# A change to a kernel

A Trainium2 kernel in raw Bass. Each change is traced through the code before it is run; then its result is given, and at the end why.

## The inputs

From the reference program:

~~~python
D_MODEL = 2048
BATCH = 1
SEQ = 256
DEPTH = 1
EPS = 1e-6
ROPE_THETA = 10000.0
Q_BLOCK = 128
MLA_HEADS = 8
MLA_Q_RANK = 768
MLA_KV_RANK = 512
MLA_NOPE = 128
MLA_ROPE = 64
MLA_V = 128
MLA_QK = MLA_NOPE + MLA_ROPE
DIFF_HEADS = 8
DIFF_HD = 64
DIFF_VD = 2 * DIFF_HD
PEER_HEADS = 8
PEER_NKEYS = 128
PEER_EXPERTS = PEER_NKEYS * PEER_NKEYS
PEER_QDIM = 256
PEER_HALF = PEER_QDIM // 2
PEER_TOPK = 16
PEER_CHUNK = 128
OFF_CQ = 0
OFF_CKV = OFF_CQ + MLA_Q_RANK
OFF_KR = OFF_CKV + MLA_KV_RANK
OFF_DQ = OFF_KR + MLA_ROPE
OFF_DK = OFF_DQ + DIFF_HEADS * 2 * DIFF_HD
OFF_DV = OFF_DK + DIFF_HEADS * 2 * DIFF_HD
OFF_GATE = OFF_DV + DIFF_HEADS * DIFF_VD
IN_COLS = OFF_GATE + 2 * D_MODEL
DEPTH_2 = 2
RET_HEADS = 4
RET_HEAD_DIM = D_MODEL // 2 // RET_HEADS
RET_WIDTH = RET_HEADS * RET_HEAD_DIM
CONV_WIDTH = D_MODEL - RET_WIDTH
CONV_K = 3
RET_CHUNK = 128
EVEN_IN = 4 * RET_WIDTH + 4 * CONV_WIDTH
ATTN_HEAD_DIM = 64
ATTN_Q_HEADS = D_MODEL // ATTN_HEAD_DIM
WINDOW = 128
def setup_inputs(seed=0):
    out = dict(first_inputs(seed))
    for name, value in second_inputs(seed + 1).items():
        if name != "x":
            out[name + "_2"] = value
    return out
def setup_inputs(seed=0):
    import zlib
    import numpy as np
    out = dict(_drawn_inputs(seed))
    spreads = {}
    factors = {'b_gate': 4.206,
     'g_cq': 5.305,
     'g_ckv': 3.95,
     'od_norm_w_2': 8.0,
     'od_q_norm_w_2': 8.0,
     'od_k_norm_w_2': 8.0,
     'od_sinks_2': 56.242}
    for name, (base, spread) in spreads.items():
        noise = np.random.default_rng([zlib.crc32(name.encode()), seed]).standard_normal(out[name].shape)
        drawn = base * np.exp(spread * noise) if base else spread * noise
        out[name] = __import__('jax').numpy.asarray(drawn.astype(out[name].dtype))
    for name, factor in factors.items():
        out[name] = (out[name] * factor).astype(out[name].dtype)
    return out
~~~

## The kernel

This version passes the check below. Parts that the changes do not touch are left out, as marked.

~~~python
from contextlib import ExitStack
import concourse.bass as bass
from concourse import mybir
import numpy as np
P = 128
T = 256
D = 2048
F32, F32R, U32 = mybir.dt.float32, mybir.dt.float32r, mybir.dt.uint32
ALU, ACT, AX = mybir.AluOpType, mybir.ActivationFunctionType, mybir.AxisListType
EPS = 1e-6
RAW_SLOTS = 4
DEEP_FROM = {4: 4, 5: 5, 6: 72, 7: 73}
DEEP_TILE = 33
SPLIT_SLOTS = 2
BLOCK = 1024
W = 512
# ... lines 17 to 27 left out
STREAM = [("w_narrow", 8), ("w_att", 64), ("w_gate", 64), ("w_uq", 9), ("w_ukv", 8), ("w_ob", 16), ("w_oa", 16),
          ("w_out", 32), ("w_qp", 32), ("w_u", 256), ("w_v", 256), ("w_ein", 128), ("w_eout", 32),
          ("w_oin", 72), ("w_oout", 32)]
FIRST = {}
# ... lines 32 to 36 left out
GEMMS = {"w_narrow": (1, 8), "w_att": (8, 8), "w_gate": (8, 8), "w_uq": (3, 3), "w_ukv": (4, 2), "w_oa": (4, 4),
         "w_ob": (4, 4), "w_out": (4, 8), "w_qp": (4, 8), "w_ein": (16, 8), "w_eout": (4, 8), "w_oin": (9, 8),
         "w_oout": (4, 8)}
N_EXPERT_TILES = 128
# ... lines 41 to 63 left out
def row_slots():
    last = {s: -1 for s in range(ROW_SLOTS)}
    slots, uses, before = [], [], []
    count = [0] * (ROW_SLOTS + len(ROW_FROM))
    for m in range(TAIL_PARTS):
        last.update({n: -1 for n, first in ROW_FROM.items() if first == m})
        s = min(last, key=lambda n: last[n])
        count[s] += 1
        slots.append(s)
        uses.append(count[s])
        before.append(last[s])
        last[s] = m
    return slots, uses, before
ROW_SLOT, ROW_USE, ROW_LAST = row_slots()
LEAD = 3
WARM = 6
# ... lines 80 to 85 stand in the diff
def raw_slots():
    last = {s: None for s in range(RAW_SLOTS)}
    order, slots, uses, before = None, [], [], []
    count = [0] * (RAW_SLOTS + len(DEEP_FROM))
    for g in range(N_BLOCKS):
        v = g - FIRST["w_v"]
        if v < 0:
            s = g % RAW_SLOTS
        elif v < 2 * N_EXPERT_TILES:
            last.update({n: None for n, first in DEEP_FROM.items() if first == v})
            s = min(last, key=lambda n: -1 if last[n] is None else last[n])
        else:
            order = order or sorted(range(RAW_SLOTS), key=lambda n: last[n])
            s = order[(g - FIRST["w_ein"]) % RAW_SLOTS]
# ... lines 100 to 110 left out
FIRST_CHUNK = {}
# ... lines 112 to 118 left out
    def next(self, k=1):
        self.n += k
        return self.n
def build(nc, a, out, x2_dram, gates_dram):
    with ExitStack() as ctx:
        def sb(name, cols, dt=F32):
            return ctx.enter_context(nc.sbuf_tensor(name, [P, cols], dt))
        def sem(name):
            return ctx.enter_context(nc.semaphore(name))
# ... lines 128 to 133 left out
        hi = [sb(f"hi{s}", BLOCK, F32R) for s in range(SPLIT_SLOTS)]
        lo = [sb(f"lo{s}", BLOCK, F32R) for s in range(SPLIT_SLOTS)]
# ... lines 136 to 142 left out
        xt_hi, xt_lo = xt[:, :, 0], xt[:, :, 1]
# ... lines 144 to 179 left out
        QM = at(82.5, 2, 1536)
# ... lines 181 to 184 left out
        O1 = at(115.5, 2, 1024)
        JUNK = at(115.5, 2048)
        COS, SIN = at(123.5, 2, 64), at(124, 2, 64)
# ... lines 188 to 192 left out
        QRO = at(16, 2, 512)
        S_1 = [at(16 + 1.625 * k, 386) for k in range(3)]
        PT_1 = [at(21 + 1.5 * k, 384) for k in range(2)]
        S_D = [at(82.5 + 1.625 * k, 386) for k in range(3)]
# ... lines 197 to 201 left out
        JUNK2 = at(94.5, 2, W)
        REP = at(17, 2, P)
        QPT = at(50.5, 16, T)
# ... lines 205 to 274 left out
        JUNK3 = at(52, 2, W)
        bank = [ctx.enter_context(nc.psum_tensor(f"bank{b}", [P, 512], F32)) for b in range(8)]
# ... lines 277 to 279 left out
        squared = sem("squared")
        x3_in = sem("x3_in")
        u_sum = sem("u_sum")
        raw_loaded = [sem(f"raw_loaded{s}") for s in range(RAW_SLOTS + len(DEEP_FROM))]
        hi_ready = sem("hi_ready")
        lo_ready = sem("lo_ready")
        block_used = sem("block_used")
        hi_used = sem("hi_used")
# ... lines 288 to 293 stand in the diff
        act_step = sem("act_step")
        norm_in = sem("norm_in")
        norm_root = sem("norm_root")
        tm_ready = sem("tm_ready")
        region_free = sem("region_free")
        act_in = sem("act_in")
        act_out = sem("act_out")
        x2_saved = sem("x2_saved")
# ... lines 302 to 350 left out
        def _(sp):
            def load(name, b, i, per):
                g = FIRST[name] + b
                width = a[name].shape[2]
                if i is None:
                    if RAW_LAST[g] is not None:
                        sp.wait_ge(lo_ready, 2 * (RAW_LAST[g] + 1))
                    src = a[name][b]
                else:
                    sp.wait_ge(lo_ready, i * (2 * per) + 2 * (RAW_LAST[g] + 1))
                    src = a[name][i * per + b]
                sp.dma_start(raw[RAW_SLOT[g]][:, 0:width], src).then_inc(raw_loaded[RAW_SLOT[g]], 16)
            def load_oin(b):
                g = FIRST["w_oin"] + b
                nb = GEMMS["w_oin"][1]
                sp.wait_ge(lo_ready, 2 * (RAW_LAST[g] + 1))
                sp.dma_start(raw[RAW_SLOT[g]][:, :], a["w_oin"][OIN_ORDER[b // nb] * nb + b % nb])\
                  .then_inc(raw_loaded[RAW_SLOT[g]], 16)
            def load_v(b, src):
                g = FIRST["w_v"] + b
                sp.wait_ge(lo_ready, 2 * (RAW_LAST[g] + 1))
                sp.dma_start(raw[RAW_SLOT[g]][:, :], a["w_v"][src]).then_inc(raw_loaded[RAW_SLOT[g]], 16)
            def load_eout(b):
                g = FIRST["w_eout"] + b
                nb = GEMMS["w_eout"][1]
                sp.wait_ge(lo_ready, 2 * (RAW_LAST[g] + 1))
                sp.dma_start(raw[RAW_SLOT[g]][:, :], a["w_eout"][b // nb * nb + (b + nb // 2) % nb])\
                  .then_inc(raw_loaded[RAW_SLOT[g]], 16)
            def load_x(q, part=0, parts=1):
                n = W // parts
                s = slice(q * W + part * n, q * W + part * n + n)
                sp.dma_start(X[:, :, s], a["x"].rearrange("(t p) d -> p t d", p=P)[:, :, s])\
                  .then_inc(x_in[4 if part else q], 16)
            def store(c):
                s = slice(c * W, c * W + W)
# ... lines 386 to 394 left out
            for name, n in STREAM:
# ... lines 396 to 403 left out
                if name == "w_v":
                    for b in range(n - 4):
# ... lines 406 to 409 left out
                        if b == DEEP_FROM[6]:
                            sp.wait_ge(block_used, 2 * (FIRST["w_v"] + 2 * DEEP_TILE))
# ... lines 412 to 436 left out
            sp.dma_start(out[0:P, 3 * W:4 * W], X3[:, 0, 3 * W:4 * W]).then_inc(out_saved, 16)
            sp.wait_ge(out_saved, 16 * 5)
        @block.gpsimd
        def _(gp):
# ... lines 441 to 457 left out
            gp.wait_ge(block_used, 2 * 12)
# ... lines 459 to 461 left out
            for c in range(12):
                gp.wait_ge(block_used, 2 * (24 + 6 * c))
# ... lines 464 to 486 left out
            def take_rows(m):
                i, part = divmod(m, 2)
                if m == ROW_FROM[3]:
                    gp.wait_ge(block_used, 2 * (FIRST["w_v"] + 2 * ROW_TILE))
# ... lines 491 to 500 left out
            def take_gates(n):
                if n == EARLY_GROUPS:
                    gp.wait_ge(block_used, 2 * FIRST["w_v"])
# ... lines 504 to 524 left out
            for m in range(ROW_SLOTS, TAIL_PARTS):
# ... lines 526 to 533 left out
                if m >= X2_FROM and m % 4 == 0 and n_x2 < 8:
                    c, t = divmod(n_x2, 2)
                    w = slice(c * W, c * W + W)
                    if n_x2 == 0:
                        gp.wait_ge(block_used, 2 * (FIRST["w_v"] + 2 * 54))
# ... lines 539 to 542 left out
            gp.wait_ge(block_used, 2 * FIRST["w_ein"])
            row("g_final", G_FINAL, 7)
            gp.wait_ge(x3_in, 8)
# ... lines 546 to 557 left out
        def mla_unit(h):
            return dict(qk=[(TT[:, h], TT[:, 12 + h]), (TT[:, 8 + h // 2], KR_HIGH if h % 2 else KR_LOW)],
                        v=[KV[:, t, h * 256 + 128:h * 256 + 256] for t in range(2)],
                        o=[O1[:, t, h * 128:h * 128 + 128] for t in range(2)], vd=128, sink=None,
                        norm=None)
        def diff_unit(u):
            h, rows = u // 2, slice(64 * (u % 2), 64 * (u % 2) + 64)
# ... lines 565 to 568 left out
        def swa_unit(h):
            g = h // (AH // AKV)
            rows = slice(64 * (h % 2), 64 * (h % 2) + 64)
# ... lines 572 to 575 left out
        ATT = [dict(units=[mla_unit(h) for h in range(H)], scale=MLA_SCALE, mask=CAUSAL, S=S_1, PT=PT_1,
# ... lines 577 to 588 left out
        TURNS = {
# ... lines 590 to 592 left out
            "mla": [[QM[:, t, h * 192:h * 192 + 128] for t in range(2)] for h in range(8)]
                   + [cols(QRO, k) for k in range(4)]
                   + [[KV[:, t, h * 256:h * 256 + 128] for t in range(2)] for h in range(8)] + [cols(KR2, 0)],
            "oa": [cols(O1, k) for k in range(8)],
# ... lines 597 to 613 left out
        def _(pe):
            turns = Count()
            ready = Count()
            def turn_pair(pair):
                n = turns.next()
# ... lines 619 to 621 left out
                for k, tile in enumerate(pair):
                    for t in range(2):
                        mm = pe.transpose(dst[:, k * T + t * P:k * T + t * P + P], tile[t], ident[:, :])
                mm.then_inc(turned, 1)
            def last_block(g, b, k, h_, l_):
                pe.wait_ge(hi_ready, 2 * b + 2)
                for t in range(2):
                    acc, s = bank[2 * (g % 2) + t][:, :], slice(t * P, t * P + P)
                    for kk in range(2):
                        w = slice(kk * W, kk * W + W)
                        pe.matmul(acc, xt_hi[:, k + kk, s], h_[:, w], start=False, stop=False)
                        pe.matmul(acc, xt_lo[:, k + kk, s], h_[:, w], start=False, stop=False)
                    pe.wait_ge(lo_ready, 2 * b + 2)
                    for kk in range(2):
                        mm = pe.matmul(acc, xt_hi[:, k + kk, s], l_[:, kk * W:kk * W + W], start=False, stop=kk == 1)
                    mm.then_inc(block_used, 1)
            def gemm_chunk(name, c, i, body, width=W, beside=None, slot=0, first_wait=None, feed=None):
                _, nb = GEMMS[name]
                g = FIRST_CHUNK[name] + c
                if i is not None:
                    pe.wait_ge(chunk_out, i * body + g - 1)
                elif g >= 2:
                    pe.wait_ge(chunk_out, g - 1)
                for q in range(nb):
# ... lines 646 to 652 stand in the diff
                        last_block(g, b, 2 * home(name, q), h_, l_)
                        continue
                    for kk in range(2):
                        there = 2 * b + kk + 1 if i is None else i * (2 * body * nb) + (2 * b + kk + 1)
                        k = 2 * home(name, q) + kk
                        s = slice(kk * width, kk * width + width)
                        first, last = q == 0 and kk == 0, q == nb - 1 and kk == 1
# ... lines 660 to 665 stand in the diff
                            pe.matmul(acc[t], xl[t], h_[:, s], start=False, stop=False)
                        pe.wait_ge(lo_ready, there)
                        for t in range(2):
                            mm = pe.matmul(acc[t], xh[t], l_[:, s], start=False, stop=last)
                        if width == W:
                            mm.then_inc(block_used, 1)
                    if width < W:
                        mm.then_inc(block_used, 2)
# ... lines 674 to 692 left out
            def gemm(name, head=0, tail=0, beside=None, first_wait=None, feed=None):
                n, nb = GEMMS[name]
                loops = (n - head - tail) // 2 if n >= 8 else 0
                for c in range(head):
                    gemm_chunk(name, c, None, 0, first_wait=first_wait if c == 0 else None, feed=feed if c == 0 else None)
# ... lines 698 to 701 left out
                for c in range(head + 2 * loops, n):
                    slot = (c - (n - tail)) * nb
                    gemm_chunk(name, c, None, 0, W, beside if slot >= 0 else None, slot,
                               first_wait if c == 0 else None, feed if c == 0 else None)
            def attention_steps(k):
                A, s = ATT[k], att[k]
                U = A["units"]
                def scores(u):
# ... lines 710 to 714 left out
                    for o, q0, k0, n in ((0, 0, 0, 128), (128, 128, 0, 256)):
                        for j, (q, kk) in enumerate(qk):
                            mm = pe.matmul(dst[:, o:o + n], q[:, q0:q0 + 128], kk[:, k0:k0 + n], start=j == 0,
                                           stop=j == len(qk) - 1)
                    mm.then_inc(s["scores"], 1)
                def turn_probs(u):
# ... lines 721 to 725 left out
                    S = A["S"][u % 3]
                    for j, o in enumerate((0, 129, 257)):
                        mm = pe.transpose(dst[:, j * P:j * P + P], S[:, o:o + 128], ident[:, :])
                    mm.then_inc(s["turned"], 1)
# ... lines 730 to 776 left out
            gemm_chunk("w_narrow", 0, None, 0, width=320, first_wait=turned_from(turns.n), feed=feeder("h1", x_there, 2))
# ... lines 778 to 780 left out
            def diff_scores(h):
                if h >= 1:
                    pe.wait_ge(att[1]["masked"], 2 * h)
                for o, q0, k0, n in ((0, 0, 0, 128), (128, 128, 0, 256)):
                    for w in range(2):
                        q, k = ATT[1]["units"][2 * h + w]["qk"][0]
                        mm = pe.matmul(bank[ATT[1]["score_banks"][w]][:, o:o + n], q[:, q0:q0 + 128], k[:, k0:k0 + n],
                                       start=True, stop=True, tile_position=(64 * w, 0))
                mm.then_inc(att[1]["scores"], 2)
            def turn_mixed(h):
# ... lines 791 to 793 left out
                for j, o in enumerate((0, 129, 257)):
                    mm = pe.transpose(bank[5][:, j * P:j * P + P], S_D[2 * h % 3][:, o:o + 128], ident[:, :])
                mm.then_inc(att[1]["turned"], 1)
# ... lines 797 to 804 left out
            def beside_gate(slot):
# ... lines 806 to 809 left out
                if slot == 25:
                    pe.wait_ge(turn_out, turns.n)
# ... lines 812 to 827 left out
            first_lat = turns.n - 4
            turn_pair(pairs("lat")[4])
            def beside_ukv(slot):
                if slot == 5:
                    pe.wait_ge(tm_ready, ready.next())
                if slot >= 5:
                    turn_pair(pairs("ob")[slot - 5])
            gemm("w_uq", first_wait=turned_from(first_lat))
            gemm("w_ukv", tail=4, beside=beside_ukv, first_wait=turned_from(first_lat + 3))
# ... lines 837 to 843 stand in the diff
            gemm("w_ob", tail=4, beside=beside_ob, first_wait=turned_from(first_ob))
            pe.wait_ge(chunk_out, FIRST_CHUNK["w_oa"] - 1)
            pe.wait_ge(turn_out, turns.n)
            first_oa = turns.n
            feed_oa = attention()
            def merged_there(j):
                pe.wait_ge(chunk_out, FIRST_CHUNK["w_oa"] + j // 2 + 1)
            def beside_oa(slot):
# ... lines 852 to 855 left out
            gemm("w_oa", tail=4, beside=beside_oa, first_wait=turned_from(first_oa), feed=feed_oa)
            first_merged = turns.n - 6
# ... lines 858 to 863 left out
            gemm("w_out", tail=4, beside=beside_out, first_wait=turned_from(first_merged),
                 feed=late_feeder("merged", merged_there))
            def qp_scores(c):
# ... lines 867 to 869 left out
                for t in range(2):
                    for j in range(4):
                        mm = pe.matmul(bank[QP_BANKS[c % 2][t]][:, j * P:j * P + P], QPT[:, 4 * c + j, t * P:t * P + P],
                                       KEYS[:, j % 2], start=True, stop=True)
                    mm.then_inc(score_mm, 1)
            def beside_qp(slot):
                if slot in (13, 21, 29, 37):
                    qp_scores(slot // 8 - 1)
                if slot == 13:
                    pe.wait_ge(tm_ready, ready.next())
                    for t in range(2):
                        mm = pe.transpose(bank[7][:, t * P:t * P + P], REP[:, t], ident[:, :])
                    mm.then_inc(rstd_turned, 1)
            first_h2 = turns.n - 6
            feed = late_feeder("h2", x2_there)
            def high_by_tokens(acc, h_, s, k, first):
                return pe.matmul(acc[:, :], h_[:, s], xt[:, qp_tile(k)].rearrange("p w t -> p (w t)"), start=first,
                                 stop=False)
            def low_by_tokens(acc, l_, s, k, last):
                return pe.matmul(acc[:, 0:T], l_[:, s], xt_hi[:, qp_tile(k)], start=False, stop=last)
            for c in range(4):
                for q in range(8):
# ... lines 892 to 897 left out
                    if c == 1 and q == 0:
                        pe.wait_ge(chunk_out, FIRST_CHUNK["w_qp"])
                        pe.wait_ge(turn_out, turns.n)
# ... lines 901 to 904 left out
                    h_, l_ = hi[b % 2], lo[b % 2]
                    for kk in range(2):
                        parts = [slice(kk * W + n * P, kk * W + n * P + P) for n in range(4)]
                        pe.wait_ge(hi_ready, 2 * b + kk + 1)
                        for n in range(4):
                            high_by_tokens(bank[QP_BANKS[c % 2][n]], h_, parts[n], 2 * q + kk, q == 0 and kk == 0)
                        pe.wait_ge(lo_ready, 2 * b + kk + 1)
                        for n in range(4):
                            mm = low_by_tokens(bank[QP_BANKS[c % 2][n]], l_, parts[n], 2 * q + kk, q == 7 and kk == 1)
                        mm.then_inc(block_used, 1)
                    beside_qp(8 * c + q)
            def low_late(g, b, q, half, n):
                g, b, k = (g, b, 8 * q + n) if half else (g, b - 1, 4 + n) if q else (g - 1, b - 1, 12 + n)
                return low_by_tokens(bank[6 + g % 2], lo[b % 2], slice(k % 8 * P, k % 8 * P + P), k, k == 15)
            def expert_u(j, i):
# ... lines 920 to 924 left out
                for q in range(2):
                    b = FIRST["w_u"] + 2 * j + q
                    for half in range(2):
                        there = 2 * b + half + 1
                        late = j > 0 or q > 0 or half > 0 or i is not None
                        pe.wait_ge(hi_ready, there if i is None else i * 16 + there)
                        if late:
                            pe.wait_ge(lo_ready, there - 1 if i is None else i * 16 + there - 1)
                        for n in range(4):
                            kk = 4 * half + n
                            mm = high_by_tokens(bank[6 + g % 2], hi[b % 2], slice(kk * P, kk * P + P), 8 * q + kk,
                                                8 * q + kk == 0)
                            if n == 3:
                                mm.then_inc(hi_used, 1)
                            if late:
                                mm = low_late(g, b, q, half, n)
                        if late:
                            mm.then_inc(block_used, 1)
# ... lines 943 to 949 left out
            pe.wait_ge(lo_ready, 2 * FIRST["w_v"])
            for n in range(4):
                mm = low_late(FIRST_CHUNK["w_u"] + N_EXPERT_TILES, FIRST["w_v"], 0, 0, n)
            mm.then_inc(block_used, 1)
            def expert_v(j, q, b, i, first, last):
                if q == 0:
                    pe.wait_ge(wlo_ready, j + 1 if i is None else i * 2 + (j + 1))
                h_, l_ = hi[b % 2], lo[b % 2]
# ... lines 958 to 962 left out
                for n in range(2):
                    pe.wait_ge(hi_ready, there + n + 1)
# ... lines 965 to 969 left out
                pe.wait_ge(lo_ready, there + 2)
                for n in range(2):
                    pe.matmul(acc[n][0], w_first[0], l_[:, s[n]], start=False, stop=last)
                    pe.matmul(acc[n][1], w_rest, l_[:, s[n]], start=False, stop=last).then_inc(block_used, 1)
# ... lines 974 to 984 left out
            def x3_there(j):
                if j % 2 == 0:
                    pe.wait_ge(x3_in, j + 2)
# ... lines 988 to 990 left out
            def ret_scores(h):
                if h >= 2:
                    pe.wait_ge(ret_s, h - 1)
                else:
                    pe.wait_ge(turn_out, turns.n)
                for o, k0, q0, n in ((0, 0, 0, 256), (256, 128, 128, 128)):
                    for j in range(2):
                        mm = pe.matmul(bank[4 + h % 2][:, o:o + n], T2[:, 8 + 2 * h + j, k0:k0 + 128],
                                       T2[:, 2 * h + j, q0:q0 + n], start=j == 0, stop=j == 1)
                mm.then_inc(ret_mm, 1)
# ... lines 1001 to 1028 left out
            gemm("w_ein", head=2, tail=10, beside=beside_ein, first_wait=turned_from(turns.n),
# ... lines 1030 to 1045 left out
            gemm("w_eout", tail=4, beside=beside_eout, first_wait=even_parts, feed=late_feeder("even", even_there))
# ... lines 1047 to 1049 left out
            def turn_qk(pair):
# ... lines 1051 to 1055 left out
                for k, tile in enumerate(pair):
                    for t in range(2):
                        mm = pe.transpose(bank[6][:, k * T + t * P:k * T + t * P + P], tile[t], ident[:, :])
                mm.then_inc(qk_turned, 1)
            def turn_gates(j):
# ... lines 1061 to 1066 left out
                for k, tile in enumerate(pairs("o3")[j]):
                    for t in range(2):
                        mm = pe.transpose(dst[:, k * T + t * P:k * T + t * P + P], tile[t], ident[:, :])
                mm.then_inc(turned, 1)
            def swa_scores(u):
                if u >= 2:
                    pe.wait_ge(swa["masked"], u)
                for o, q0, k0, n in ((0, 0, 0, 128), (128, 128, 0, 256)):
                    for w in range(2):
                        q, k = units[u + w]["qk"][0]
                        mm = pe.matmul(bank[ATT[2]["score_banks"][w]][:, o:o + n], q[:, q0:q0 + 128], k[:, k0:k0 + n],
                                       start=True, stop=True, tile_position=(64 * w, 0))
                mm.then_inc(swa["scores"], 2)
            def swa_turn(u):
# ... lines 1081 to 1083 left out
                for j, o in enumerate((0, 129, 257)):
                    mm = pe.transpose(bank[5][:, j * P:j * P + P], S_3[u % 4][:, o:o + 128], ident[:, :])
                mm.then_inc(swa["turned"], 1)
            def swa_values(u):
# ... lines 1088 to 1092 left out
                for t, q0 in ((0, 0), (1, 128)):
                    for w in range(2):
                        v, rows = units[u + w]["v"][t], units[u + w]["rows"]
                        mm = pe.matmul(bank[6][rows, q0:T], v, PT_3[w][:, 128 * 2 * t:T + 128 * t], start=t == 0,
                                       stop=t == 1, tile_position=(0, 64 * w))
                mm.then_inc(swa["pv"], 2)
# ... lines 1099 to 1121 left out
            gemm("w_oin", tail=9, beside=beside_oin, first_wait=turned_from(first_h4), feed=late_feeder("h4", x4_there))
            first_o3 = turns.n - 6
# ... lines 1124 to 1128 left out
            gemm("w_oout", first_wait=turned_from(first_o3), feed=feed_o3)
        @block.scalar
        def _(act):
            steps = Count()
            turns = Count()
# ... lines 1134 to 1139 left out
            def split(b, i=None, per=0, width=BLOCK, parts=2):
                if i is None and b >= N_BLOCKS:
                    return
                s, d = RAW_SLOT[b], b % SPLIT_SLOTS
# ... lines 1144 to 1147 left out
                for part in range(parts):
                    used = 2 * (b - SPLIT_SLOTS) + (2 // parts) * (part + 1)
                    if FIRST["w_u"] <= b - SPLIT_SLOTS < FIRST["w_v"]:
                        act.wait_ge(lo_ready, used if i is None else i * (2 * per) + used)
                        used -= 2 * FIRST["w_u"]
                        act.wait_ge(hi_used, used if i is None else i * (2 * per) + used)
                    elif i is not None:
                        act.wait_ge(block_used, i * (2 * per) + used)
                    elif b >= SPLIT_SLOTS:
                        act.wait_ge(block_used, used)
                    c = slice(part * width // parts, (part + 1) * width // parts)
                    act.activation(hi[d][:, c], raw[s][:, c], ACT.Copy).then_inc(hi_ready, 2 // parts)
            def gemm(name, head=0, tail=0, beside=None, beside_head=None, feed=None):
                n, nb = GEMMS[name]
                width = 640 if name == "w_narrow" else BLOCK
# ... lines 1163 to 1166 left out
                def plain(q):
                    split(b0 + q, width=width if q < n * nb - 1 else BLOCK, parts=1 if width < BLOCK and q < n * nb - 1 else 2)
# ... lines 1169 to 1178 left out
                for q in range((head + 2 * loops) * nb, n * nb):
                    plain(q)
                    if beside is not None and q >= (n - tail) * nb:
                        beside(q - (n - tail) * nb)
            def gain_pair(name, g, j):
                n = turns.next()
                act.wait_ge(turned, n)
                for e in range(2):
# ... lines 1187 to 1192 stand in the diff
                act.wait_ge(turned, n)
                k = 2 * home(name, j)
                act.activation(xt_hi[:, k:k + 2], bank[4 + n % 2][:, :].rearrange("p (k t) -> p k t", t=T), ACT.Copy)\
                   .then_inc(turn_hi, 1)
            def whole(give, lead=LEAD):
                def feed(q):
                    for j in range(0 if q < 0 else min(8, lead + q), min(8, lead + q + 1)):
                        give(j)
# ... lines 1201 to 1221 left out
            def attention_steps(k):
                A, s = ATT[k], att[k]
                U = A["units"]
                def exp(u):
                    act.wait_ge(s["masked"], u + 1)
                    S = A["S"][u % len(A["S"])]
# ... lines 1228 to 1266 left out
            gain_pair("w_narrow", G_H1, 0)
            split(0, width=640, parts=1)
# ... lines 1269 to 1281 left out
            gemm("w_narrow", feed=whole(lambda j: gain_pair("w_narrow", G_H1, j) if j else None, 2))
# ... lines 1283 to 1366 left out
            def take_low(j, i=None):
                b = FIRST["w_u"] + 2 * j + 2
                act.wait_ge(block_used, 2 * b if i is None else i * 16 + 2 * b)
# ... lines 1370 to 1411 left out
            def high_weights(j):
                if j >= 2:
                    act.wait_ge(block_used, 2 * (FIRST["w_v"] + 2 * (j - 1)))
# ... lines 1415 to 1420 left out
            def split_v(j):
# ... lines 1422 to 1427 left out
                if j == N_EXPERT_TILES - 1:
                    act.wait_ge(block_used, 2 * (FIRST["w_ein"] - 2))
# ... lines 1430 to 1444 left out
            def beside_ein(slot):
# ... lines 1446 to 1454 left out
                if 73 <= slot < 77:
                    j = slot - 73
                    act.wait_ge(conv_ready, 2 * j + 2)
                    act.wait_ge(block_used, 2 * (FIRST["w_ein"] + 120 + j + 1))
                    act.activation(xt_hi[:, 2 * j:2 * j + 2], T2[:, 8 + 2 * j:10 + 2 * j], ACT.Copy).then_inc(conv_hi, 1)
                if slot == 79:
                    plain_pair("w_eout", 4)
            def head_ein(slot):
                if 2 <= slot < 10:
                    n, t = divmod(slot - 2, 2)
                    act.wait_ge(x3_in, max(2 * n + 2, 4))
# ... lines 1466 to 1510 left out
            def gated_pair(j):
                act.wait_ge(gated3, j + 1)
                act.activation(xt_hi[:, 2 * j:2 * j + 2], OT3[:, 2 * j:2 * j + 2], ACT.Copy).then_inc(turn_hi, 1)
# ... lines 1514 to 1555 left out
            act.dma_start(out[P:2 * P, 3 * W:4 * W], X3[:, 1, 3 * W:4 * W]).then_inc(out_saved, 16)
        @block.vector
        def _(dve):
            steps = Count()
            turns = Count()
# ... lines 1561 to 1565 left out
            def split(b, i=None, per=0, width=BLOCK, parts=2):
                if i is None and b >= N_BLOCKS:
                    return
                s, d = RAW_SLOT[b], b % SPLIT_SLOTS
                for part in range(parts):
                    there = 2 * b + (2 // parts) * (part + 1)
                    dve.wait_ge(hi_ready, there if i is None else i * (2 * per) + there)
                    if FIRST["w_u"] <= b - SPLIT_SLOTS < FIRST["w_v"]:
                        used = there - 2 * SPLIT_SLOTS
                        dve.wait_ge(block_used, used if i is None else i * (2 * per) + used)
                    c = slice(part * width // parts, (part + 1) * width // parts)
                    dve.tensor_tensor(lo[d][:, c], raw[s][:, c], hi[d][:, c].bitcast(F32), ALU.subtract)\
                       .then_inc(lo_ready, 2 // parts)
            owed = []
            def gemm(name, take, head=0, tail=0, beside=None, beside_head=None, feed=None, spread=False):
# ... lines 1581 to 1583 left out
                width = 640 if name == "w_narrow" else BLOCK
                loops = (n - head - tail) // 2 if n >= 8 else 0
                def chunk(c, i):
                    b = FIRST[name] + 1 + c * nb
                    g = FIRST_CHUNK[name] + c
                    for q in range(nb):
                        split(b + q, i, 2 * nb, width if q < nb - 1 else BLOCK, 1 if width < BLOCK and q < nb - 1 else 2)
# ... lines 1591 to 1598 left out
                    if i is None and b + nb > N_BLOCKS:
                        dve.wait_ge(block_used, 2 * N_BLOCKS - 1)
                        take(c, i, 0, bank[2 * (g % 2)])
                        dve.wait_ge(block_used, 2 * N_BLOCKS)
                        take(c, i, 1, bank[2 * (g % 2) + 1]).then_inc(chunk_out, 1)
                        return
                    if i is None:
                        dve.wait_ge(block_used, 2 * (b + nb - 1))
                    else:
                        dve.wait_ge(block_used, i * (4 * nb) + 2 * (b + nb - 1))
# ... lines 1609 to 1622 left out
            def span(c, i, o=0):
                return slice(o + c * W, o + c * W + W) if i is None else bass.ds(i * (2 * W) + (o + c * W), W)
            def copy_to(dst):
                return lambda c, i, t, acc: dve.tensor_copy(dst[:, t, span(c, i)], acc[:, :])
            def plain_pair(name, j):
                n = turns.next()
                dve.wait_ge(turn_hi, n_hi.next())
                k = 2 * home(name, j)
# ... lines 1631 to 1643 stand in the diff
                    for j in range(0 if q < 0 else min(8, lead + q), min(8, lead + q + 1)):
                        give(j)
                return feed
            def late(name, give):
                def feed(q):
                    if q in LATE[name]:
                        give(LATE[name][q])
                return feed
# ... lines 1652 to 1658 left out
            def turn_halves(low, high, cols):
                n = turns.next()
# ... lines 1661 to 1663 left out
            def turn_take(name, dst, j):
                k = len(pairs(name)[j])
                n = turns.next()
# ... lines 1667 to 1669 left out
            n_hi = Count()
# ... lines 1671 to 1682 left out
            def rope(src, dst, n, d, cos, sin, scratch):
                h = d // 2
                rot = scratch[:, 0:n * d].rearrange("p (n d) -> p n d", n=n)
                dve.tensor_tensor(rot[:, :, 0:h], src[:, :, h:d], sin[:, 0:h].unsqueeze(1).to_broadcast([P, n, h]),
                                  ALU.mult)
                done(dve.tensor_tensor(rot[:, :, h:d], src[:, :, 0:h],
                                       sin[:, h:d].unsqueeze(1).to_broadcast([P, n, h]), ALU.mult))
                done(dve.tensor_tensor(src, src, cos.unsqueeze(1).to_broadcast([P, n, d]), ALU.mult))
                for x in dst:
                    ins = dve.tensor_tensor(x, src, rot, ALU.add)
                done(ins)
            def heads(v, n):
                return v.rearrange("p (n d) -> p n d", n=n)
# ... lines 1696 to 1759 left out
            gemm("w_narrow", lambda c, i, t, acc: dve.tensor_copy(CQV[:, t, 512:832], acc[:, 0:320]),
                 feed=whole(lambda j: gain_pair("w_narrow", G_H1, j) if j else None, 2))
# ... lines 1762 to 1780 left out
            def mix(h):
                dve.wait_ge(att[1]["exp"], 2 * h + 2)
                j = 4 * (h % 4)
                first, second = S_D[2 * h % 3], S_D[(2 * h + 1) % 3]
# ... lines 1785 to 1801 left out
            def beside_gate(slot):
# ... lines 1803 to 1805 left out
                if slot < 12:
                    t, part = divmod(slot, 6)
                    q = heads(DD[:, t, 0:2048], 32)
                    rot = heads(JUNK, 32)
                    h = slice(16 * (part % 2), 16 * (part % 2) + 16)
                    if part == 0:
                        dve.tensor_tensor(rot[:, :, 0:32], q[:, :, 32:64],
                                          SIN[:, t, 0:32].unsqueeze(1).to_broadcast([P, 32, 32]), ALU.mult)
                    if part == 1:
                        done(dve.tensor_tensor(rot[:, :, 32:64], q[:, :, 0:32],
                                               SIN[:, t, 32:64].unsqueeze(1).to_broadcast([P, 32, 32]), ALU.mult))
                    if part in (2, 3):
                        done(mul(q[:, h], COS[:, t].unsqueeze(1).to_broadcast([P, 16, 64])))
# ... lines 1819 to 1863 left out
            def beside_uq(slot):
                if slot < 4:
# ... lines 1866 to 1868 left out
                    else:
                        done(dve.tensor_reduce(ss2[:, 8 * t:8 * t + 8], heads(SQ_D[:, t], 8), AX.X, ALU.add))
                if slot == 4:
                    dve.sem_inc(norm_in, 1)
            def beside_ukv(slot):
# ... lines 1874 to 1876 left out
                if 1 <= slot < 5:
                    t = (slot - 1) // 2
                    o = heads(O_D[:, t], 8)
# ... lines 1880 to 1889 left out
            gemm("w_uq", copy_to(QM), tail=3, beside=beside_uq)
            gemm("w_ukv", copy_to(KV), tail=4, beside=beside_ukv)
            plain_pair("w_ob", 2)
            plain_pair("w_ob", 3)
            dve.wait_ge(chunk_out, FIRST_CHUNK["w_ob"])
            dve.wait_ge(act_out, gives.n)
            def beside_ob(slot):
                if slot == 0:
                    for t in range(2):
                        rope(heads(CQV[:, t, 768:832], 1),
                             [KR2[:, t, 64 * w:64 * w + 64].unsqueeze(1) for w in range(2)], 1, 64, COS[:, t],
# ... lines 1901 to 1911 stand in the diff
                    if j < 10:
                        turn_take("mla", TT, j)
                    else:
                        turn_halves(KR_LOW[0:64, :], KR_HIGH[64:128, :], T)
            def take_b(c, i, t, acc):
                g = GATES[:, t, D + c * W:D + c * W + W]
                return dve.tensor_tensor(g, acc[:, :], g, ALU.mult)
            gemm("w_ob", take_b, tail=4, beside=beside_ob)
# ... lines 1920 to 1923 left out
            def take_a(c, i, t, acc):
# ... lines 1925 to 1927 left out
                return dve.tensor_tensor(MERGED[:, t, s], g, GATES[:, t, D + c * W:D + c * W + W], ALU.add)
# ... lines 1929 to 1938 left out
            def beside_qp(slot):
# ... lines 1940 to 1951 left out
                if 0 <= c < 4 and n < 4:
                    if n == 0:
                        dve.wait_ge(block_used, 2 * (FIRST["w_qp"] + 8 * (c + 1)))
# ... lines 1955 to 2141 left out
            def add_first(n):
                s = slice(n * W, n * W + W)
                dve.tensor_tensor(X3[:, 0, s], bank[n][:, :], H2[:, 0, s], ALU.add).then_inc(x3_in, 1)
# ... lines 2145 to 2149 left out
            def add_shifted(n):
# ... lines 2151 to 2153 left out
                dve.tensor_tensor(X3[:, 1, s], ACC[:, s], SHIFTED[:, s], ALU.add).then_inc(x3_in, 1)
            m = 0
            for j in range(N_EXPERT_TILES):
# ... lines 2157 to 2159 left out
                if j == N_EXPERT_TILES - 1:
                    dve.wait_ge(block_used, 2 * (FIRST["w_ein"] - 2))
# ... lines 2162 to 2187 left out
            def beside_ein(slot):
                if slot == 0:
                    dve.wait_ge(chunk_out, FIRST_CHUNK["w_ein"] + 6)
# ... lines 2191 to 2234 left out
                if slot in (36, 38):
                    t = slot // 2 - 18
                    dve.wait_ge(chunk_out, FIRST_CHUNK["w_ein"] + 10)
# ... lines 2238 to 2242 left out
                if 41 <= slot < 45:
# ... lines 2244 to 2248 left out
                    if slot == 44:
                        dve.wait_ge(turn_out, turns.n)
# ... lines 2251 to 2276 left out
                if 74 <= slot < 78:
                    j = slot - 74
                    dve.wait_ge(conv_hi, j + 1)
                    dve.tensor_tensor(xt_lo[:, 2 * j:2 * j + 2], T2[:, 8 + 2 * j:10 + 2 * j],
                                      xt_hi[:, 2 * j:2 * j + 2].bitcast(F32), ALU.subtract).then_inc(conv_lo, 1)
# ... lines 2282 to 2315 left out
            def give_ein(j):
                if j == 3:
                    dve.wait_ge(block_used, 2 * FIRST["w_ein"])
# ... lines 2319 to 2361 left out
            def low_pair(j):
                dve.wait_ge(turn_hi, n_hi.next())
# ... lines 2364 to 2467 left out
def _blocks(w, width=W):
# ... lines 2469 to 2532 left out
~~~

## The check

Each version is built for the chip and then run in the instruction-level simulator with its race detector on. The run must end, and the outputs must be finite and agree with the reference within bounds. A version can fail by a data race, a semaphore race, a deadlock, NaN or inf, wrong values, a read of memory that it has not written, or a refusal by the build. The simulator fills memory that was never written with NaN and refuses most reads of bytes that still belong to an earlier tile. The race detector takes semaphore waits and drains, with what follows from them, as order. Queue order serves between TensorE's matmuls and transposes, except in the row-tile case below; on another engine it does not order a compute instruction's write after an earlier compute instruction's read, whatever the distance. It also counts as data races, when nothing orders them, two engines on one PSUM bank and 32-partition quadrant, reads included; two matmuls from different row tiles of one tiling mode into one bank and quadrant; and two Pool instructions in which different Q7 cores both read or both write the same 16 partitions, the cores being counted from each operand's start partition. A wait on an engine's compute instruction covers its earlier compute instructions. Most reads of SBUF or PSUM bytes last written under another tensor's name are refused, padding included.

## Change 1, to the kernel above

~~~diff
--- before.py
+++ after.py
@@ -80,6 +80,7 @@
 G_H1, G_H2, G_E, G_H4, G_F = range(0, 80, 16)
 OIN_ORDER = [4, 0, 1, 2, 3, 5, 6, 7, 8]
 HOME = {"w_ukv": [3, 4], "w_ob": [0, 1, 2, 5], "w_out": [4, 5, 6, 7, 0, 1, 2, 3]}
+FIRST_LO = {"w_narrow": 1, "w_ein": 2}
 HOME_QP = [4, 5, 6, 7, 0, 1, 2, 3]
 QP_BANKS = [(0, 1, 6, 7), (2, 3, 4, 5)]
 LATE = {"merged": {2: 6, 3: 7}, "h2": {1: 6, 2: 7}, "even": {3: 2, 4: 3}, "h4": {1: 6, 2: 7}, "o3": {4: 6, 5: 7}}
@@ -288,6 +289,8 @@
         chunk_out = sem("chunk_out")
         turned = sem("turned")
         turn_hi = sem("turn_hi")
+        first_hi = sem("first_hi")
+        first_lo = sem("first_lo")
         turn_out = sem("turn_out")
         side = [sem(f"side{k}") for k in range(12)]
         dve_step = sem("dve_step")
@@ -646,7 +649,7 @@
                     b = FIRST[name] + c * nb + q
                     if feed is not None:
                         feed(q)
-                    if first_wait is not None:
+                    if first_wait is not None and not (name in FIRST_LO and q == 0):
                         first_wait(q)
                     h_, l_ = hi[b % SPLIT_SLOTS], lo[b % SPLIT_SLOTS]
                     if b == N_BLOCKS - 1:
@@ -660,6 +663,11 @@
                         acc = [bank[2 * (g % 2) + t][:, 0:width] for t in range(2)]
                         xh = [xt_hi[:, k, t * P:t * P + P] for t in range(2)]
                         xl = [xt_lo[:, k, t * P:t * P + P] for t in range(2)]
+                        if first_wait is not None and name in FIRST_LO and q == 0:
+                            if kk == 0:
+                                pe.wait_ge(first_lo, FIRST_LO[name])
+                            else:
+                                first_wait(q)
                         pe.wait_ge(hi_ready, there)
                         for t in range(2):
                             pe.matmul(acc[t], xh[t], h_[:, s], start=first, stop=False)
@@ -837,7 +845,7 @@
             first_ob = turns.n - 3
             turn_pair(pairs("ob")[3])
             def beside_ob(slot):
-                if slot == 4:
+                if slot == 8:
                     pe.wait_ge(tm_ready, ready.next())
                 if 4 <= slot < 15:
                     turn_pair(pairs("mla")[slot - 4])
@@ -1187,6 +1195,8 @@
                     k = 2 * home(name, j) + e
                     ins = act.activation(xt_hi[:, k], bank[4 + n % 2][:, e * T:e * T + T], ACT.Copy,
                                          scale=gain[:, g + 2 * j + e:g + 2 * j + e + 1])
+                    if e == 0 and j == 0 and name in FIRST_LO:
+                        ins.then_inc(first_hi, 1)
                 ins.then_inc(turn_hi, 1)
             def plain_pair(name, j):
                 n = turns.next()
@@ -1631,13 +1641,19 @@
                 dve.tensor_tensor(xt_lo[:, k:k + 2], bank[4 + n % 2][:, :].rearrange("p (k t) -> p k t", t=T),
                                   xt_hi[:, k:k + 2].bitcast(F32), ALU.subtract).then_inc(turn_out, 1)
             def gain_pair(name, g, j):
-                n = turns.next()
-                dve.wait_ge(turn_hi, n_hi.next())
+                n, hi_there = turns.next(), n_hi.next()
                 for e in range(2):
                     k = 2 * home(name, j) + e
+                    first = e == 0 and j == 0 and name in FIRST_LO
+                    if first:
+                        dve.wait_ge(first_hi, FIRST_LO[name])
+                    else:
+                        dve.wait_ge(turn_hi, hi_there)
                     ins = dve.scalar_tensor_tensor(out=xt_lo[:, k], in0=bank[4 + n % 2][:, e * T:e * T + T],
                                                    scalar=gain[:, g + 2 * j + e:g + 2 * j + e + 1],
                                                    in1=xt_hi[:, k].bitcast(F32), op0=ALU.mult, op1=ALU.subtract)
+                    if first:
+                        ins.then_inc(first_lo, 1)
                 ins.then_inc(turn_out, 1)
             def whole(give, lead=LEAD):
                 def feed(q):
@@ -1901,11 +1917,11 @@
                              SIN[:, t], O1[:, 0])
                     dve.memset(KR_LOW[64:128, :], 0.0)
                     done(dve.memset(KR_HIGH[0:64, :], 0.0))
-                if slot in (1, 2):
-                    t = slot - 1
-                    q = heads(QM[:, t], 8)[:, :, 128:192]
-                    rope(q, [heads(QRO[:, t], 8)], 8, 64, COS[:, t], SIN[:, t], O1[:, 0])
-                if slot == 3:
+                if 1 <= slot < 5:
+                    t, some = (slot - 1) // 2, slice(4 * ((slot - 1) % 2), 4 * ((slot - 1) % 2) + 4)
+                    q = heads(QM[:, t], 8)[:, some, 128:192]
+                    rope(q, [heads(QRO[:, t], 8)[:, some]], 4, 64, COS[:, t], SIN[:, t], O1[:, 0])
+                if slot == 4:
                     ready()
                 if 5 <= slot < 16:
                     j = slot - 5
~~~

### Trace

1. The diff, hunk by hunk.
- Constants: `FIRST_LO = {"w_narrow": 1, "w_ein": 2}` is new.
- Semaphores: `first_hi` and `first_lo` are new.
- PE `gemm_chunk`: for a name in `FIRST_LO` and q == 0, `first_wait(q)` is skipped before the block. It is replaced by `pe.wait_ge(first_lo, ...)` at kk 0 and `first_wait(q)` at kk 1. Operands are `xt_hi`, `xt_lo` and the accumulator banks.
- PE `beside_ob`: the `tm_ready` wait moves from slot 4 to slot 8. The transposes read QM, QRO, KV and KR2 and write the turn banks.
- ACT `gain_pair`: the e == 0 activation of pair 0 increments `first_hi`.
- DVE `gain_pair`: for pair 0, e == 0 waits on `first_hi` and increments `first_lo`, and e == 1 waits on `turn_hi`. It reads `bank[4 + n % 2]` and writes `xt_lo`.
- DVE `beside_ob`: the rope of QM runs in four parts, slots 1 to 4, and `ready()` moves from slot 3 to slot 4. Buffers are QM, QRO and the scratch `O1[:, 0]`.

2. Do the new counts match? In `w_narrow`, ACT runs `gain_pair("w_narrow", G_H1, 0)` once. The feed gives `gain_pair(...) if j else None`, so j = 0 is not repeated. Thus `first_hi` goes 0 to 1, DVE waits for 1, its e = 0 instruction takes `first_lo` to 1, and PE waits for 1. For `w_ein` the constant is 2, which fits one more pair 0. The call lines for `w_ein` are left out. On DVE, `n, hi_there = turns.next(), n_hi.next()` advances each counter once, as before.

3. Does PE read an x tile too early? At q = 0, kk = 0 the tile is k = 2 * home(name, 0), which is 0 for `w_narrow` if `home` is the identity where HOME has no entry; its body is left out. Its matmuls read `xt_hi[:, k]` and `xt_lo[:, k]`. DVE's e = 0 instruction writes `xt_lo[:, k]` after `first_hi`, which comes from ACT's write of `xt_hi[:, k]`. PE's wait on `first_lo` therefore covers both. At kk = 1 the tile is k + 1. `first_wait(q)` runs there before the matmuls, so the old wait still stands before the second tile. For q = 1 and later, the condition `not (name in FIRST_LO and q == 0)` is true and `first_wait(q)` runs at the top. The operands are covered.

4. Can the new waits form a cycle? In `gain_pair`, ACT's pair 0 waits for `turned` only. DVE's e = 0 needs ACT's e = 0, and DVE's e = 1 needs ACT's e = 1. PE needs DVE's e = 0 and then the old wait. ACT issues both activations before its next `split`. Every arrow points to something issued earlier, so these lines make no cycle.

5. Which PSUM accesses does the early DVE start place side by side? ACT, for one n:
`ins = act.activation(xt_hi[:, k], bank[4 + n % 2][:, e * T:e * T + T], ACT.Copy, ...)`
DVE, for the same n:
`in0=bank[4 + n % 2][:, e * T:e * T + T]`
With T = 256 and fp32, e = 0 reads bytes 0 to 1023 and e = 1 reads bytes 1024 to 2047. Each bank is `[P, 512]` F32, 2048 bytes, so both halves lie in one bank and both reads cover all 128 partitions, which is all four quadrants.

6. Order for pair 0 before the change: ACT e0, ACT e1 with `turn_hi`, DVE waits for `turn_hi`, DVE e0, DVE e1. Both ACT reads ended before DVE touched the bank. After the change: ACT e0 increments `first_hi`, and DVE e0 waits for `first_hi` >= 1 and reads the bank. ACT e1 waits for nothing from DVE and comes directly after ACT e0 on its queue.
Is ACT e1 ordered before DVE e0? DVE e0 has only the `first_hi` wait, which covers ACT e0 and what precedes it. `turn_hi` is waited for only at e = 1.
Is DVE e0 ordered before ACT e1? Between the two activations the printed loop holds only `if e == 0 and j == 0 and name in FIRST_LO: ins.then_inc(first_hi, 1)`, with no `act.wait_ge`.
Neither direction is ordered.

7. Would two reads at disjoint columns be harmless? No. The Trainium skill's page on PSUM, the Partial Sum Buffer, says that a ScalarE read with a VectorE read of one bank and quadrant raises the collision error even at disjoint columns, and that colliding reads return wrong data. The check likewise counts two engines on one bank and quadrant, reads included. With nothing to order the two, only a different bank or quadrant would help, and the e index changes neither. The suspicion stands for `w_narrow` pair 0, the first pair of the kernel, and recurs for `w_ein` if it uses the same helper.

8. The moved `tm_ready` wait. GEMMS["w_ob"] is (4, 4) with tail 4, so slots are 0 to 15. The "mla" list is 8 QM tiles, 4 QRO, 8 KV and 1 KR2. Taken in twos that is 11 pairs: 0 to 3 are QM, 4 and 5 QRO, 6 to 9 KV, 10 KR2. Slots 4 to 7 turn pairs 0 to 3, and slot 8 turns pair 4, the first that reads QRO. QM columns `h * 192:h * 192 + 128` are written by the `w_uq` copies. At chunk 1 of `w_ob` PE has waited for `chunk_out` >= g - 1 = FIRST_CHUNK["w_ob"], which covers every chunk of `w_uq` and `w_ukv`. The rope in flight touches only columns 128 to 191 of each head, disjoint from those reads. QRO and KR2 are read after the slot 8 wait.

9. The rope split. Slots 1, 2, 3, 4 give t = 0, 0, 1, 1 and `some` = 0:4, 4:8, 0:4, 4:8. Source and destination are both [P, 4, 64], and the scratch is 256 of 1024 columns. Each `rope` ends in `done(ins)`, before the next one rewrites the scratch; the body of `done` is left out. `ready()` at slot 4 follows the last part.

10. Can PE at slot 8 hang on DVE slot 4? DVE slot 4 follows the split of block FIRST + 5, whose ACT part needs block FIRST + 3 used, and the take of chunk 0, which needs blocks FIRST to FIRST + 3. PE has passed all of these by slot 8. PE slot 6 reuses the bank of pair 0, which DVE frees at slot 5 after the split of FIRST + 6; that needs block FIRST + 4 used, which PE did at slot 4. No cycle.

11. Weighing. The counts, the x tile order, the moved `tm_ready` wait and the rope parts hold on the printed lines. What fails is the first `gain_pair`: ACT's e = 1 read and DVE's e = 0 read share a PSUM bank and all its quadrants with no wait between them. The missing order is there on every schedule, at the start of the run, before any other changed place. The forecast is a data race in the form of a PSUM bank conflict.

Verdict before the run: it fails with a data race (chance of passing: 4 in 100).

### Result

The version failed with a data race.

~~~text
PsumBankConflict: PSUM bank conflict (core 0): DVE READ(bank5) and the earlier Activation READ(bank5) both use PSUM bank 5, partitions 0-31, and nothing orders them: the earlier instruction is Activation instruction #8 and engine DVE is only synchronized with Activation instructions through #7.
Prior Instruction I-16106 : ACT Activation out=[dt.float32r@xt_set+512:[[8192, 128], [1, 256]]] in=[dt.float32@bank5_set+256:[[512, 128], [1, 256]], 0, dt.float32@gain_set+1:[[80, 128], [1, 1]], 0] func=ActivationFunctionType.Copy  update:S[turn_hi]++1
Current Instruction I-23281 : DVE TensorScalarPtr wait:S[first_hi]>=1 out=[dt.float32r@xt_set+256:[[8192, 128], [1, 256]]] in=[dt.float32@bank5_set:[[512, 128], [1, 256]], dt.float32@gain_set:[[80, 128], [1, 1]], dt.float32@xt_set:[[8192, 128], [1, 256]]] op0=AluOpType.mult reverse0=False op1=AluOpType.subtract reverse1=False apply_transpose=False is_tensor_scalar_addr=False is_scalar_tensor_tensor=True is_tensor_tensor_scan=False negate_second_output=False  update:S[first_lo]++1
~~~

## Trying a fix

Step 6 found it: ACT #8 is the e = 1 read with `turn_hi`; DVE's e = 0 read of bank5 waits only for `first_hi`, #7. DVE must wait for `turn_hi` before e = 0. `first_lo` keeps PE's early start, in `w_narrow` and `w_ein` alike.

~~~diff
--- before.py
+++ after.py
@@ -290,5 +290,4 @@
         turned = sem("turned")
         turn_hi = sem("turn_hi")
-        first_hi = sem("first_hi")
         first_lo = sem("first_lo")
         turn_out = sem("turn_out")
@@ -1196,6 +1195,4 @@
                     ins = act.activation(xt_hi[:, k], bank[4 + n % 2][:, e * T:e * T + T], ACT.Copy,
                                          scale=gain[:, g + 2 * j + e:g + 2 * j + e + 1])
-                    if e == 0 and j == 0 and name in FIRST_LO:
-                        ins.then_inc(first_hi, 1)
                 ins.then_inc(turn_hi, 1)
             def plain_pair(name, j):
@@ -1642,16 +1639,12 @@
                                   xt_hi[:, k:k + 2].bitcast(F32), ALU.subtract).then_inc(turn_out, 1)
             def gain_pair(name, g, j):
-                n, hi_there = turns.next(), n_hi.next()
+                n = turns.next()
+                dve.wait_ge(turn_hi, n_hi.next())
                 for e in range(2):
                     k = 2 * home(name, j) + e
-                    first = e == 0 and j == 0 and name in FIRST_LO
-                    if first:
-                        dve.wait_ge(first_hi, FIRST_LO[name])
-                    else:
-                        dve.wait_ge(turn_hi, hi_there)
                     ins = dve.scalar_tensor_tensor(out=xt_lo[:, k], in0=bank[4 + n % 2][:, e * T:e * T + T],
                                                    scalar=gain[:, g + 2 * j + e:g + 2 * j + e + 1],
                                                    in1=xt_hi[:, k].bitcast(F32), op0=ALU.mult, op1=ALU.subtract)
-                    if first:
+                    if e == 0 and j == 0 and name in FIRST_LO:
                         ins.then_inc(first_lo, 1)
                 ins.then_inc(turn_out, 1)
~~~

Both ACT reads of the bank now end before either DVE read, as before the change. PE still starts its first tile on `first_lo`, which now also covers ACT's second activation. `first_hi` has no user left and goes. No new wait points backwards. The remaining risks are the count 2 for `w_ein`, whose call is left out, and the rope parts, hidden so far by the early stop. Chance of passing: 86 in 100.

The patched version passed the check.

The run confirms that waiting for `turn_hi` before both DVE reads removes the bank conflict, and the check found no other fault in the patched version; the patched version was not run on a chip. The patch cures the fault. It gives up the overlap of DVE's e = 0 with ACT's e = 1, while PE's start on `first_lo` stays. For `w_ein` the try relied on left-out calls; the run ended, but tested no hunk alone.

## Why change 1 failed

The deciding rule, stated by the check and by the Trainium skill's PSUM page, is that two engines must not use one bank and quadrant at the same time, even for two reads of disjoint columns; without an order between them the check counts a race.

Before the change, `dve.wait_ge(turn_hi, n_hi.next())` stood ahead of both DVE reads.

A chip would be harmed if the reads overlap: the skill page measured error status 1004 and mostly wrong data for ScalarE read against VectorE read. This kernel on a chip: not run.

The trace in hindsight. Steps 5 and 6 decided it and hold. The trace named no second fault, and none showed. The patched version keeps the moved `tm_ready` wait and the rope split, so its passing run bears out steps 8 to 10, though together with everything else. The count 2 for `w_ein` in step 2 rested on left-out calls; the patched version still makes PE wait for that count and its run ended, so the count is reached. Step 3 rested on the left-out body of `home`; the tile of `w_narrow` that it takes as 0 agrees with the output offsets in the message. Step 9 rested on `done`. The recurrence at `w_ein` in step 7 is likely, not run: the failing run stopped before it.

To carry over. When another engine is let start after an earlier instruction of a group instead of after the last, check whether the group's remaining instructions use a PSUM bank and quadrant that the other engine now uses with nothing to order the two, whatever the columns and even if both only read.
